# A change to a kernel

A Trainium2 kernel in raw Bass. Each change is traced through the code before it is run; then its result is given, and at the end why.

## The inputs

From the reference program:

~~~python
D_MODEL = 1024
BATCH = 1
SEQ = 1024
DEPTH = 1
DEC_BATCH = 8
DEC_SEQ = 8
PAST_LEN = 1024
PAGE_SIZE = 128
MIX_W = D_MODEL
ATTN_W = MIX_W // 2
POOL_W = MIX_W - ATTN_W
HEAD_DIM = 64
N_HEADS = ATTN_W // HEAD_DIM
N_KV_HEADS = 2
HEADS_PER_KV = N_HEADS // N_KV_HEADS
SCALE = HEAD_DIM ** -0.5
ROT_DIM = HEAD_DIM // 4
ROPE_THETA = 500000.0
CMP_LEN = 32
CMP_STRIDE = 16
CMP_HID = HEAD_DIM
SEL_BLOCK = 64
SEL_TOPN = 16
WINDOW = 512
Q_BLOCK = 128
FORCE_BONUS = 1000.0
POOL_WINDOWS = (2, 4, 8, 16)
N_POOL_GROUPS = len(POOL_WINDOWS)
POOL_CH = POOL_W // N_POOL_GROUPS
POOL_HIST = max(POOL_WINDOWS) - 1
N_MEM = 256
MEM_HEADS = 4
MEM_HEAD_DIM = 128
MEM_W = MEM_HEADS * MEM_HEAD_DIM
D_FF = 4 * D_MODEL
EPS = 1e-6
KV_W = 2 * N_KV_HEADS * HEAD_DIM
IN_SPLITS = (ATTN_W, ATTN_W + KV_W, ATTN_W + 2 * KV_W, ATTN_W + 3 * KV_W, ATTN_W + 3 * KV_W + 3 * N_HEADS)
N_IN = ATTN_W + 3 * KV_W + 3 * N_HEADS + POOL_W
kernel_name = 'nsa_pool_hybrid_decode_step'
~~~

The reference program's inputs, by name, type and shape:

~~~text
x_prompt: float32 [1, 1024, 1024]
x_sample: float32 [8, 8, 1024]
cache_cmp_kv: float32 [1, 80, 128, 2, 2, 64]
cache_sel_kv: float32 [1, 80, 128, 2, 2, 64]
cache_win_kv: float32 [1, 8, 512, 2, 2, 64]
state_pool: float32 [1, 8, 15, 512]
cache_mem_kv: float32 [1, 8, 256, 2, 4, 128]
page_table: int32 [8, 8]
mem_prompt: float32 [1, 256, 1024]
w_in: float32 [1, 1024, 1816]
pe_cmp: float32 [1, 2, 32, 64]
w_cmp1: float32 [1, 2, 2048, 64]
w_cmp2: float32 [1, 2, 64, 64]
w_pool: float32 [1, 4, 128, 128]
g_attn_out: float32 [1, 512]
pool_scale: float32 [1, 512]
w_out: float32 [1, 1024, 1024]
g_norm1: float32 [1, 1024]
g_norm2: float32 [1, 1024]
g_mem: float32 [1, 1024]
w_mq: float32 [1, 1024, 512]
w_mkv: float32 [1, 1024, 1024]
w_mo: float32 [1, 512, 1024]
g_norm3: float32 [1, 1024]
w_up: float32 [1, 1024, 4096]
w_down: float32 [1, 4096, 1024]
g_final: float32 [1024]
~~~

## The kernel

This version passes the check below. Parts that the changes do not touch are left out, as marked.

~~~python
from contextlib import ExitStack
import numpy as np
import concourse.bass as bass
from concourse import mybir
F32 = mybir.dt.float32
F32R = mybir.dt.float32r
I32 = mybir.dt.int32
ALU = mybir.AluOpType
ACT = mybir.ActivationFunctionType
AX = mybir.AxisListType
P = 128
DM = 1024
SEQ = 1024
DB, DT = 8, 8
PAST = 1024
PAGE = 128
# ... lines 17 to 26 left out
NCMP = NCH - 1
# ... lines 28 to 32 left out
EPS = 1e-6
NT = SEQ // P + 1
KC = DM // P
NEG = -1e30
TOK = SEQ + DB * DT
def rows_of(i):
    return P if i < NT - 1 else DB * DT
class Phase:
# ... lines 41 to 43 left out
    def sb(self, name, shape, dt=F32, side=None):
        return self.ctx.enter_context(self.nc.sbuf_tensor(f"{self.tag}_{name}", shape, dt, side=side))
    def ps(self, name, shape):
        return self.ctx.enter_context(self.nc.psum_tensor(f"{self.tag}_{name}", shape, F32))
    def sem(self, name):
        s = self.nc.alloc_semaphore(f"{self.tag}_{name}")
        self.sems.append(s)
        return s
# ... lines 52 to 57 left out
        self.eng, self.sem, self.n = eng, sem, 0
# ... lines 59 to 62 left out
def project(nc, tag, ident, table, t, o, yq, q_rot, x_of, ahead, s_mem, s_kv):
# ... lines 64 to 67 left out
    MEM = NMEM // P
    tiles = [0, n_s] + list(range(1, n_s))
    n = MEM + len(tiles)
    sources = [mem[i] for i in range(MEM)] + [x_of(i) for i in tiles]
    rows = [P] * MEM + [rows_of(i) for i in tiles]
# ... lines 73 to 76 left out
    RAW = 4
# ... lines 78 to 81 left out
    with ExitStack() as ctx:
        ph = Phase(nc, ctx, tag)
# ... lines 84 to 91 left out
        gT = ph.sb("gT", [P, 2, KC])
        stat = ph.sb("stat", [P, 2, n])
# ... lines 94 to 97 left out
        s_w = [ph.sem(f"weight_slot{k}_loaded") for k in range(RAW)]
# ... lines 99 to 107 left out
        s_sum = ph.sem("squares_summed")
        s_ms = ph.sem("mean_square_made")
        s_sd = ph.sem("root_taken")
        s_xn = ph.sem("x_scaled")
        s_tr = ph.sem("x_transposed")
# ... lines 113 to 161 left out
        with nc.Block() as block:
# ... lines 163 to 198 left out
            def _(act):
# ... lines 200 to 202 left out
                def square_sum(j):
# ... lines 204 to 212 left out
                    nc.scalar.activation(yq[0:r, y_of[j], 0:DM], x_t[0:r, j % 2, :], ACT.Square,
                                         accum_out=stat[0:r, 0, j:j + 1]).then_inc(s_sum, 1)
# ... lines 215 to 457 left out
def pool_branch(nc, t, ident, x_of, mT, y_new, w_raw, s_w, s_pool, p_pool, s_st, gain, s_gain):
# ... lines 459 to 463 left out
    with ExitStack() as ctx:
        ph = Phase(nc, ctx, "pool")
# ... lines 466 to 470 left out
        junk = ph.sb("junk", [P, DM])
        gT = ph.sb("gT", [P, KC])
        stat = ph.sb("stat", [P, 4, NT])
# ... lines 474 to 485 left out
        s_c = ph.sem("constants_loaded")
        s_sum = ph.sem("squares_summed")
        s_ms = ph.sem("mean_square_made")
        s_sd = ph.sem("root_taken")
        s_xn = ph.sem("x_scaled")
        s_tr = ph.sem("x_transposed")
# ... lines 492 to 515 left out
        with nc.Block() as block:
# ... lines 517 to 615 left out
            def _(act):
                act.dma_start(gT[:, :], t["g_norm1"][0].rearrange("(c p) -> p c", p=P),
                              allow_slow_non_contiguous=True).then_inc(s_g, 16)
                def square_sum(i):
# ... lines 620 to 626 left out
                    nc.scalar.activation(junk[0:r, :], x_t[0:r, i % XS, :], ACT.Square,
                                         accum_out=stat[0:r, 0, i:i + 1]).then_inc(s_sum, 1)
                    act.wait_ge(s_ms, i + 1)
                    nc.scalar.activation(stat[0:r, 2, i:i + 1], stat[0:r, 1, i:i + 1], ACT.Sqrt).then_inc(s_sd, 1)
                def hi(i):
                    r = rows_of(i)
                    for h in range(2):
                        act.wait_ge(s_tr, 2 * i + h + 1)
                        nc.scalar.copy(xT_hi[:, 4 * h:4 * h + 4, i * P:i * P + r], psT[h][:, :, 0:r]).then_inc(s_th, 1)
                def weight_hi(c):
# ... lines 637 to 639 left out
                    nc.scalar.mul(w_hi[:, c, :], slots[:, c % WS, :], gT[:, c:c + 1]).then_inc(s_hi, 1)
# ... lines 641 to 652 left out
                def write_mix(g):
                    for k, (a, b) in enumerate(cols):
                        n = 3 * groups.index(g) + k
                        act.wait_ge(s_mix, n + 1)
                        nc.scalar.copy(mT[:, g, a:b], psM[n % 2][:, 0:b - a]).then_inc(s_m, 1)
# ... lines 658 to 704 left out
            def _(dve):
                chain = Chain(dve, s_dve)
                def scale_x(i):
                    r = rows_of(i)
                    dve.wait_ge(s_sum, i + 1)
                    nc.vector.tensor_scalar(stat[0:r, 1, i:i + 1], stat[0:r, 0, i:i + 1], 1.0 / DM, EPS,
                                            ALU.mult, ALU.add).then_inc(s_ms, 1)
                    dve.wait_ge(s_sd, i + 1)
# ... lines 713 to 773 left out
                dve.wait_ge(s_c, 48)
# ... lines 775 to 777 left out
CMP_RAW = 3
N_SP = 4
class CompressInputs:
    def __init__(self, nc, ctx, t, table):
        ph = Phase(nc, ctx, "cmpin")
        self.t, self.table = t, table
        self.raw = [ph.sb(f"raw{k}", [P, 4, 2, 2 * NG, HD], side="right") for k in range(CMP_RAW - 1)]
# ... lines 785 to 787 left out
        self.s_raw = [ph.sem(f"pages_slot{k}_loaded") for k in range(CMP_RAW)]
        self.s_raw_act = [ph.sem(f"last_page_slot{k}_loaded") for k in range(CMP_RAW)]
        self.s_raw_pool = [ph.sem(f"late_pages_slot{k}_loaded") for k in range(CMP_RAW)]
        self.s_sel = [ph.sem(f"sample{b}_selected_pages_loaded") for b in range(2)]
        self.phase = ph
        self.s_c = ph.sem("weights_loaded")
        self.s_pl = ph.sem("pe_loaded")
    def load_pages(self, eng, q, pages, loaded):
        cache = self.t["cache_cmp_kv"][0].rearrange("n (p r) u g d -> n p (r u g d)", r=2)
        half = PAGE // 2
        for n in pages:
            page = eng.value_load(self.table[0:1, q * DB + n:q * DB + n + 1], min_val=0, max_val=cache.shape[0] - 1)
            dst = self.raw[q % CMP_RAW][half * (n % 2):half * (n % 2) + half, n // 2].rearrange("p r c d -> p (r c d)")
            eng.dma_start(dst, cache[bass.DynSlice(page, 1)].rearrange("a p f -> (a p) f")
                          ).then_inc(loaded[q % CMP_RAW], 16)
# ... lines 803 to 813 left out
    def load_ahead(self, eng):
        self.load_pages(eng, 0, range(PAST // PAGE), self.s_raw)
        for c in range(2):
            for r in range(2):
                src = self.t["w_cmp1"][0, c].rearrange("(r j p) h -> r p j h", r=2, p=P)[r]
                eng.dma_start(self.w1[:, c, :, r, :], src).then_inc(self.s_c, 16)
            for k in range(2):
                eng.dma_start(self.w2[:, c, k * HD:(k + 1) * HD], self.t["w_cmp2"][0, c]).then_inc(self.s_c, 16)
# ... lines 822 to 825 left out
def compress(nc, t, ident, ahead, o, ck_s, cv_s, ck_hi, ck_lo, cv_p, s_stored, n_stored):
    n_seq = DB + 1
    n_j = STRIDE // 2
    n_pages = PAST // PAGE
    RAW = CMP_RAW
    w1, w2, pe_t, s_raw, s_c, s_pl = ahead.w1, ahead.w2, ahead.pe_t, ahead.s_raw, ahead.s_c, ahead.s_pl
    batches = [range(a, min(a + 2, n_seq)) for a in range(0, n_seq, 2)]
    n_b = len(batches)
    with ExitStack() as ctx:
        ph = Phase(nc, ctx, "cmp")
        ahead.raw.append(ph.sb("raw2", [P, 4, 2, 2 * NG, HD]))
        raw = ahead.raw
        pairs = ph.sb("paired", [P, 2, 4, 2 * NG, 2, HD])
# ... lines 839 to 846 left out
        psT = [ph.ps(f"psT{k}", [P, 4, P]) for k in range(3)]
        psU = [ph.ps(f"psU{k}", [P, 2, NG, 2, NCH]) for k in range(2)]
        psV = [ph.ps(f"psV{k}", [HD, 4, 2 * HD]) for k in range(2)]
        psP = ph.ps("psP", [P, 512])
        psE = psP[0:HD, 256:258]
        out_p = psP[:, 0:256].rearrange("p (a g n) -> p a g n", a=2, g=NG)
        s_pair = ph.sem("columns_paired")
        s_first = ph.sem("first_columns_paired_by_vector")
        s_tr = ph.sem("tile_transposed")
# ... lines 856 to 872 left out
        def paired(q):
            return 4 * (q + 1) - 2
        with nc.Block() as block:
            @block.sync
            def _(sp):
                for q in range(RAW - 1, DB):
# ... lines 879 to 885 stand in the diff
                for b, q in enumerate((DB - 2, DB - 1)):
                    sp.wait_ge(s_pair, paired(q))
                    ahead.load_selected(sp, b)
            @block.gpsimd
# ... lines 890 to 916 stand in the diff
                    for k in range(4):
                        u = 4 * q + k
                        if q == 0 and k >= 2:
                            pe.wait_ge(s_first, k - 1)
                        else:
                            pe.wait_ge(s_pair, u + 1 if q == 0 else u - 1)
                        if u >= 3:
                            pe.wait_ge(s_rl, u - 2)
                        for cg in range(2 * NG):
                            m = nc.tensor.transpose(psT[u % 3][:, cg, :], pairs[:, q % 2, k, cg].rearrange("p r d -> p (r d)"),
                                                    ident[:, :])
                        m.then_inc(s_tr, 1)
# ... lines 929 to 942 left out
                for v in range(n_b):
# ... lines 944 to 946 left out
                    if v == 1:
                        pe.wait_ge(s_c, 16 * 8)
# ... lines 949 to 973 left out
            def _(act):
                def hi(q):
                    v = q // 2
                    for k in range(4):
                        u = 4 * q + k
                        act.wait_ge(s_tr, u + 1)
# ... lines 980 to 984 left out
                def weight_hi(c):
                    act.wait_ge(s_c, 16 * 8)
                    nc.scalar.copy(w1_hi[:, c, :, :], w1[:, c, :, :, :].rearrange("p j r h -> p j (r h)")).then_inc(s_wh, 1)
                def load_last_page(q):
                    if RAW - 1 <= q < DB:
                        if q >= RAW:
                            act.wait_ge(s_pair, paired(q - RAW))
                            act.wait_ge(s_first, 2)
# ... lines 993 to 1030 left out
            def _(dve):
                chain = Chain(dve, s_dve)
                dve.wait_ge(s_raw[0], 16 * n_pages)
                for k in range(2, 4):
                    nc.vector.tensor_copy(pairs[:, 0, k], raw[0][:, k].rearrange("p r c d -> p c r d")).then_inc(s_first, 1)
# ... lines 1036 to 1107 left out
def sample_attention(nc, t, ident, table, ahead, o, yq, q_rot, ck_s, cv_s):
    R = NH * DT
# ... lines 1110 to 1113 left out
    with ExitStack() as ctx:
        ph = Phase(nc, ctx, "smp")
# ... lines 1116 to 1129 left out
        stat = ph.sb("stat", [R2, 2, 16])
# ... lines 1131 to 1138 left out
        s_c = ph.sem("constants_loaded")
# ... lines 1140 to 1203 left out
        with nc.Block() as block:
            def load_pages(eng, first, b, queue_sem):
                if b >= KV:
                    eng.wait_ge(s_o, (b - KV) // 2 + 1)
                for n in range(first, PAST // PAGE, 2):
                    page = eng.value_load(table[0:1, b * DB + n:b * DB + n + 1], min_val=0,
                                          max_val=cache.shape[0] - 1)
                    eng.dma_start(sel_of(b)[:, n, :], cache[bass.DynSlice(page, 1)].rearrange("a p f -> (a p) f")
                                  ).then_inc(queue_sem[b % KV], 16)
# ... lines 1213 to 1499 left out
def prompt_attention(nc, t, ident, yq, q_rot, ck_hi, ck_lo, cv_p, aT):
# ... lines 1501 to 1553 left out
    with ExitStack() as ctx:
        ph = Phase(nc, ctx, "att")
# ... lines 1556 to 1567 left out
        stat = ph.sb("stat", [P, 2 * HPG, 16])
# ... lines 1569 to 1582 left out
        s_c = ph.sem("constants_loaded")
# ... lines 1584 to 1620 left out
        with nc.Block() as block:
# ... lines 1622 to 1663 left out
            def _(pe):
                def product(u, arg):
# ... lines 1666 to 1669 left out
                    rows = NCMP if branch == 2 else P
# ... lines 1671 to 1682 left out
                rows = sample_rows(yq)
# ... lines 1684 to 1759 left out
            def _(act):
                act.wait_ge(s_c, 16)
                nc.scalar.copy(identR[:, :], ident[:, :]).then_inc(s_mr, 1)
# ... lines 1763 to 1766 left out
                for kind, arg in steps():
# ... lines 1768 to 1779 left out
                    elif kind == "sel exp":
# ... lines 1781 to 1786 left out
                        nc.scalar.activation(prob[:, slot, 0:nsel], flatA[:, a0:a0 + nsel], ACT.Exp, bias=stat[:, slot, 1:2],
                                             accum_out=stat[:, slot, 5:6]).then_inc(s_ea, 1)
                    elif kind == "win exp":
# ... lines 1790 to 1797 left out
                        nc.scalar.activation(prob[:, slot, P_CMP0:P_COLS], flatB[:, b1:b1 + NCH], ACT.Exp,
                                             bias=stat[:, slot, 0:1], accum_out=stat[:, slot, 4:5]).then_inc(s_eb, 1)
# ... lines 1800 to 1814 left out
            def _(dve):
# ... lines 1816 to 1824 left out
                nc.vector.reciprocal(flat_gate, flat_gate).then_inc(s_g, 1)
                dve.wait_ge(s_g, 1)
                for kind, arg in steps():
# ... lines 1828 to 1865 left out
                    elif kind == "scale":
# ... lines 1867 to 1873 left out
                        chain(nc.vector.reciprocal(st[:, 8:11], st[:, 4:7]))
# ... lines 1875 to 1887 left out
                    elif kind == "drain":
                        u = arg[0]
                        i, g = units[u]
                        dve.wait_ge(s_oc, u + 1)
                        halves = psO[:, :, :].rearrange("p (m e) t -> p e m t", e=2)
# ... lines 1893 to 1899 stand in the diff
        w_lo = ph.sb("w_lo", [P, KC, DM], F32R)
        ones = ph.sb("ones", [P, 1])
        sq = ph.sb("sq", [P, 2, KC, P])
        both = ph.sb("both", [P, 2, 2, P])
        low = ph.sb("low", [DB * DT, 2, 2, 512])
        mixg = ph.sb("mixg", [P, KC, P])
        m_hi = ph.sb("m_hi", [P, 2, KC, P], F32R)
# ... lines 1907 to 1912 stand in the diff
        s_one = ph.sem("ones_written")
        s_x = ph.sem("x_loaded")
        s_sq = ph.sem("squares_made")
        s_pair = ph.sem("square_slices_paired")
# ... lines 1917 to 1919 left out
        s_ms = ph.sem("mean_squares_made")
        s_sd = ph.sem("roots_taken")
        s_mg = ph.sem("gain_applied")
        s_mh = ph.sem("mix_hi_made")
# ... lines 1924 to 1929 stand in the diff
        def rows(j):
            return rows_of(tiles[j])
        def cols(j):
            return slice(tiles[j] * P, tiles[j] * P + rows(j))
        with nc.Block() as block:
            @block.sync
            def _(sp):
                for j in range(NT):
                    sp.dma_start(x[0:rows(j), tiles[j], :], x_of(tiles[j])).then_inc(s_x, 16)
                flat = raw[:, :, :].rearrange("p c n -> p (c n)")
                sp.wait_ge(s_hi, KC // 2)
                sp.wait_ge(s_lo, KC // 2)
                sp.dma_start(flat[:, 0:KC * AW].rearrange("p (c n) -> p c n", c=KC),
                             t["w_mq"][0].rearrange("(c p) n -> p c n", p=P)).then_inc(s_next[0], 16)
                sp.wait_ge(s_hi, KC)
                sp.wait_ge(s_lo, KC)
                sp.dma_start(flat[:, KC * AW:2 * KC * AW].rearrange("p (c n) -> p c n", c=MH),
                             t["w_mo"][0].rearrange("(c p) n -> p c n", p=P)).then_inc(s_next[1], 16)
                sp.wait_ge(s_pool_stored, 16 * (DB + 2))
# ... lines 1949 to 1954 stand in the diff
                    parts = sq[:, j % 2, :, 0:r].rearrange("p (k e f) t -> p k e f t", k=2, e=2)
                    nc.gpsimd.tensor_tensor(parts[:, :, 0], parts[:, :, 0], parts[:, :, 1], ALU.add).then_inc(s_pair, 1)
                    pool.wait_ge(s_pair, j + 1)
                    if j >= 2:
                        pool.wait_ge(s_n, j - 1)
                    nc.gpsimd.tensor_tensor(both[:, j % 2, :, 0:r], parts[:, :, 0, 0], parts[:, :, 0, 1],
                                            ALU.add).then_inc(s_both, 1)
            @block.tensor
            def _(pe):
                def sums(j):
                    r = rows(j)
                    pe.wait_ge(s_both, j + 1)
                    if j >= 2:
                        pe.wait_ge(s_ms, j - 1)
# ... lines 1969 to 1972 left out
                for j in range(NT):
                    r = rows(j)
# ... lines 1975 to 1982 left out
                    for h, c in order:
                        if j and c == 0:
                            pe.wait_ge(s_y, 2 * (j - 1) + h + 1)
# ... lines 1986 to 2009 left out
            def _(act):
                def squares(j):
                    r = rows(j)
                    if j >= 2:
                        act.wait_ge(s_both, j - 1)
                    nc.scalar.activation(sq[:, j % 2, 0:4, 0:r], aT[:, :, cols(j)], ACT.Square)
                    nc.scalar.activation(sq[:, j % 2, 4:8, 0:r], mT[:, :, cols(j)], ACT.Square).then_inc(s_sq, 1)
                def hi(j):
                    r = rows(j)
                    act.wait_ge(s_mg, j + 1)
# ... lines 2020 to 2025 stand in the diff
                    if c == 0:
                        hi(0)
                    if c == 2:
                        squares(0)
                for j in range(NT):
                    r = rows(j)
# ... lines 2032 to 2034 left out
                    act.wait_ge(s_ms, j + 1)
                    nc.scalar.activation(stat[0:r, j, 2:4], stat[0:r, j, 0:2], ACT.Sqrt).then_inc(s_sd, 1)
                    if j == SAMPLE:
                        for h in range(2):
                            act.wait_ge(s_mm, 2 * j + h + 1)
# ... lines 2040 to 2045 stand in the diff
                def gains(j):
                    r = rows(j)
                    if j:
                        dve.wait_ge(s_ml, j)
                    for k, src in enumerate((aT, mT)):
                        g = gT[:, 4 * k:4 * k + 4].unsqueeze(2).broadcast_to([P, 4, r])
                        m = nc.vector.tensor_tensor(mixg[:, 4 * k:4 * k + 4, 0:r], src[:, :, cols(j)], g, ALU.mult)
                    m.then_inc(s_mg, 1)
                def lo(j):
                    r = rows(j)
# ... lines 2056 to 2059 left out
                dve.wait_ge(s_c, 32)
                gains(0)
                for c in range(KC):
# ... lines 2063 to 2065 left out
                    nc.vector.tensor_tensor(w_lo[:, c, :], raw[:, c, :], w_hi[:, c, :].bitcast(F32),
                                            ALU.subtract).then_inc(s_lo, 1)
                dve.wait_ge(s_x, 16 * NT)
                for j in range(NT):
                    r = rows(j)
                    if j + 1 < NT:
                        gains(j + 1)
                        lo(j + 1)
                    dve.wait_ge(s_n, j + 1)
                    nc.vector.tensor_scalar(stat[0:r, j, 0:2], psN[j % 2][0:r, :], 1.0 / AW, EPS, ALU.mult,
# ... lines 2076 to 2081 stand in the diff
                            dve.wait_ge(s_low, h + 1)
                            for k in range(2):
                                chain(nc.vector.scalar_tensor_tensor(xh, low[:, h, k, :], stat[0:r, j, 4 + k:5 + k], xh,
                                                                     ALU.mult, ALU.add))
                        dve.wait_ge(s_mm, 2 * j + h + 1)
                        chain(nc.vector.scalar_tensor_tensor(xh, acc[0][h][0:r, :], stat[0:r, j, 4:5], xh, ALU.mult,
                                                             ALU.add))
                        nc.vector.scalar_tensor_tensor(xh, acc[1][h][0:r, :], stat[0:r, j, 5:6], xh, ALU.mult,
                                                       ALU.add).then_inc(s_y, 1)
class MlpInputs:
    FIRST = 3
    def __init__(self, nc, shared, stat):
        self.g_3 = shared[:, 0:DM]
        self.junk = shared[:, DM:2 * DM]
# ... lines 2096 to 2102 stand in the diff
    R = MH * DT
    MEM = 2
    r_s = DB * DT
    n_prompt = NT - 1
    tiles = [i_s] + list(range(n_prompt))
    with ExitStack() as ctx:
        ph = Phase(nc, ctx, "cross")
        wq_hi = ph.sb("wq_hi", [P, KC, AW], F32R)
        wq_lo = ph.sb("wq_lo", [P, KC, AW], F32R)
        wo_hi = ph.sb("wo_hi", [P, MH, DM], F32R)
        wo_lo = ph.sb("wo_lo", [P, MH, DM], F32R)
        gT = ph.sb("gT", [P, KC])
# ... lines 2115 to 2121 stand in the diff
        mem_p = shared[:, 4 * DM:6 * DM].rearrange("p (k n) -> p k n", k=n_kb)
        kT_hi = ph.sb("kT_hi", [P, n_kb, MH, P], F32R)
        kT_lo = ph.sb("kT_lo", [P, n_kb, MH, P], F32R)
        qm = ph.sb("qm", [P, AW])
# ... lines 2126 to 2135 left out
        psT = [ph.ps(f"psT{k}", [P, 4, P]) for k in range(2)]
        psQ = ph.ps("psQ", [P, 512])
        psS = ph.ps("psS", [P, MH, NMEM])
        psO = ph.ps("psO", [P, 4, P])
        psY = ph.ps("psY", [P, 512])
        psH = ph.ps("psH", [P, 512])
# ... lines 2142 to 2150 left out
        s_sum = ph.sem("squares_summed")
        s_ms = ph.sem("mean_square_made")
        s_sd = ph.sem("root_taken")
        s_xn = ph.sem("x_scaled")
        s_tr = ph.sem("x_transposed")
# ... lines 2156 to 2171 left out
        s_y = ph.sem("products_made")
# ... lines 2173 to 2192 left out
        with nc.Block() as block:
            @block.sync
            def _(sp):
# ... lines 2196 to 2207 left out
                sp.dma_start(mlp_in.g_3, t["g_norm3"].broadcast_to([P, DM])).then_inc(mlp_in.s_g, 16)
# ... lines 2209 to 2212 left out
            def _(pe):
                def x_transposes(p):
# ... lines 2215 to 2220 left out
                    for c in range(KC):
                        m = nc.tensor.transpose(psT[c // 4][:, c % 4, 0:r], xs[0:r, c * P:(c + 1) * P], ident[0:r, 0:r])
                        if c % 4 == 3:
                            m.then_inc(s_tr, 1)
# ... lines 2225 to 2268 left out
                def back(j, half):
# ... lines 2270 to 2279 left out
                    m.then_inc(s_y, 1)
# ... lines 2281 to 2310 left out
                for kb in range(n_kb):
                    for h in range(MH):
                        m = nc.tensor.transpose(psT[kb][:, h, :], mem_p[:, kb, h * MD:(h + 1) * MD], ident[:, :])
# ... lines 2314 to 2345 left out
            def _(act):
                def norm(p):
                    i = tiles[p]
                    r = rows_of(i)
                    if p:
# ... lines 2351 to 2357 stand in the diff
                    for h in range(2):
                        act.wait_ge(s_tr, 2 * p + h + 1)
                        if p:
                            act.wait_ge(s_q, p)
                        nc.scalar.copy(xT_hi[:, 4 * h:4 * h + 4, 0:r], psT[h][:, :, 0:r]).then_inc(s_th, 1)
                def q_copy(p):
                    r = rows_of(tiles[p])
# ... lines 2365 to 2373 left out
                def weight_hi(c):
                    src, whi, _ = weights[c]
                    act.wait_ge(s_raw[c // KC], 16)
                    if c < KC:
                        act.wait_ge(s_g, 16)
                        nc.scalar.mul(whi, src, gT[:, c:c + 1]).then_inc(s_hi, 1)
                    else:
                        nc.scalar.copy(whi, src).then_inc(s_hi, 1)
                def o_hi(j, r, src):
# ... lines 2383 to 2393 stand in the diff
                    nc.scalar.copy(kT_hi[:, kb], psT[kb][:, :, :]).then_inc(s_mh, 1)
                x_hi(1)
# ... lines 2396 to 2402 stand in the diff
                    act.wait_ge(s_m, j + 1)
                    for h in range(MH):
                        nc.scalar.activation(prob[:, h, :], psS[:, h, :], ACT.Exp, bias=sm[:, j % 2, 1, h:h + 1],
                                             scale=scale, accum_out=sm[:, j % 2, 2, h:h + 1]).then_inc(s_e, 1)
# ... lines 2407 to 2413 stand in the diff
                    for kb in range(n_kb):
                        act.wait_ge(s_pt, n_kb * j + kb + 1)
                        nc.scalar.copy(pT[:, kb], psT[kb][:, :, :]).then_inc(s_pc, 1)
# ... lines 2417 to 2424 left out
                    nc.scalar.activation(prob_s[:, :], psH[0:R, 0:NMEM], ACT.Exp, bias=sm_s[:, j % 2, 1:2],
                                         scale=scale, accum_out=sm_s[:, j % 2, 2:3]).then_inc(s_se, 1)
                    if j + 3 < NT:
                        x_hi(j + 3)
                def first_squares(i):
# ... lines 2430 to 2432 left out
                    nc.scalar.activation(mlp_in.junk, x[:, i, :], ACT.Square,
                                         accum_out=mlp_in.stat[:, 0, i, 0:1]).then_inc(s_fs, 1)
# ... lines 2435 to 2443 left out
                nc.scalar.activation(mlp_in.stat[:, 0, 0:mlp_in.FIRST, 2], mlp_in.stat[:, 0, 0:mlp_in.FIRST, 1], ACT.Sqrt
                                     ).then_inc(s_fr, 1)
            @block.vector
            def _(dve):
                chain = Chain(dve, s_dve)
# ... lines 2449 to 2459 stand in the diff
                    for h in range(2):
                        dve.wait_ge(s_th, 2 * p + h + 1)
                        nc.vector.tensor_tensor(xT_lo[:, 4 * h:4 * h + 4, 0:r], psT[h][:, :, 0:r],
                                                xT_hi[:, 4 * h:4 * h + 4, 0:r].bitcast(F32), ALU.subtract).then_inc(s_tl, 1)
# ... lines 2464 to 2467 left out
                def add_y(j, half):
                    r = rows_of(j)
                    dve.wait_ge(s_y, 2 * j + half + 1)
                    xh = x[0:r, j, 512 * half:512 * half + 512]
                    nc.vector.tensor_tensor(xh, psY[0:r, :], xh, ALU.add).then_inc(s_x, 1)
                def weight_lo(c):
                    src, whi, wlo = weights[c]
                    dve.wait_ge(s_hi, c + 1)
                    if c < KC:
                        nc.vector.scalar_tensor_tensor(wlo, src, gT[:, c:c + 1], whi.bitcast(F32), ALU.mult,
# ... lines 2478 to 2488 left out
                def sample_scale(b):
                    st = sm_s[:, b % 2]
                    dve.wait_ge(s_se, b + 1)
                    chain(nc.vector.reciprocal(st[:, 3:4], st[:, 2:3]))
                    nc.vector.tensor_scalar(prob_s[:, :], prob_s[:, :], st[:, 3:4], None, ALU.mult).then_inc(s_sp, 1)
                norm(0)
# ... lines 2495 to 2498 left out
                norm(1)
# ... lines 2500 to 2539 left out
                dve.wait_ge(s_fs, mlp_in.FIRST)
                first = mlp_in.stat[:, 0, 0:mlp_in.FIRST]
                nc.vector.tensor_scalar(first[:, :, 1], first[:, :, 0], 1.0 / DM, EPS, ALU.mult, ALU.add).then_inc(s_fm, 1)
# ... lines 2543 to 2545 left out
                dve.wait_ge(mlp_in.s_g, 16)
# ... lines 2547 to 2561 left out
def mlp(nc, t, ident, x, y_of, s_st, up_raw, dn_raw, s_r, mlp_in):
# ... lines 2563 to 2568 left out
    with ExitStack() as ctx:
        ph = Phase(nc, ctx, "mlp")
        g_3, xs, junk, stat = mlp_in.g_3, mlp_in.xs, mlp_in.junk, mlp_in.stat
# ... lines 2572 to 2590 left out
        s_sum = ph.sem("squares_summed")
        s_ms = ph.sem("mean_square_made")
        s_sd = ph.sem("root_taken")
        s_xn = ph.sem("x_scaled")
        s_tr = ph.sem("half_tile_transposed")
# ... lines 2596 to 2605 left out
        s_y = ph.sem("y_ready")
# ... lines 2607 to 2612 left out
        def rows(i):
            return rows_of(order[i])
# ... lines 2615 to 2664 left out
        with nc.Block() as block:
            @block.sync
            def _(sp):
# ... lines 2668 to 2683 left out
                sp.wait_ge(s_y, n_y + 1)
                sp.dma_start(y_of(b), x[:, b, :]).then_inc(s_sl, 16)
                for h in range(2):
                    sp.wait_ge(s_y, n_y + 2 + h)
# ... lines 2688 to 2690 left out
            def _(pool):
# ... lines 2692 to 2694 left out
                for i in range(groups[LAST][0]):
                    pool.wait_ge(s_y, i + 1)
                    pool.dma_start(y_of(order[i]), x[0:rows(i), order[i], :]).then_inc(s_st, 16)
# ... lines 2698 to 2769 left out
            def _(act):
                n_s = n_t = 0
                def norm(which, i):
                    r = rows(i)
                    if n_s:
                        act.wait_ge(s_sum, n_s)
                    nc.scalar.activation(junk[0:r, :], x[0:r, order[i], :], ACT.Square,
                                         accum_out=stat[0:r, which, order[i], 0:1]).then_inc(s_sum, 1)
                    act.wait_ge(s_ms, n_s + 1)
                    nc.scalar.activation(stat[0:r, which, order[i], 2:3], stat[0:r, which, order[i], 1:2], ACT.Sqrt).then_inc(s_sd, 1)
# ... lines 2780 to 2808 left out
                for kind, arg, n in plan:
# ... lines 2810 to 2839 left out
                    elif kind == "tail":
                        def last_square(i):
                            act.wait_ge(s_acc, 2 * (i + 1))
                            act.wait_ge(s_sum, n_s + i - groups[LAST][0])
                            nc.scalar.activation(junk[:, :], x[:, order[i], :], ACT.Square,
                                                 accum_out=stat[:, 1, order[i], 0:1]).then_inc(s_sum, 1)
                        def last_root(i):
                            act.wait_ge(s_ms, n_s + i - groups[LAST][0] + 1)
                            nc.scalar.activation(stat[:, 1, order[i], 2:3], stat[:, 1, order[i], 1:2], ACT.Sqrt).then_inc(s_sd, 1)
# ... lines 2849 to 2856 left out
            def _(dve):
                chain = Chain(dve, s_dve)
                n_s = n_t = 0
                def rms(which, i):
                    r = rows(i)
                    st = stat[0:r, which, order[i]]
                    dve.wait_ge(s_sum, n_s + 1)
                    nc.vector.tensor_scalar(st[:, 1:2], st[:, 0:1], 1.0 / DM, EPS, ALU.mult, ALU.add).then_inc(s_ms, 1)
                    dve.wait_ge(s_sd, n_s + 1)
# ... lines 2866 to 2898 left out
                for kind, arg, n in plan:
                    if kind == "norm":
# ... lines 2901 to 2908 left out
                        dve.wait_ge(s_tr, 2 * (i - 1))
# ... lines 2910 to 2927 left out
                    elif kind == "end":
                        g = arg[0]
                        for k, i in enumerate(groups[g]):
                            r = rows(i)
                            for half in range(2):
# ... lines 2933 to 2938 left out
                                nc.vector.tensor_tensor(xh, acc[k][half][0:r, :], xh, ALU.add).then_inc(s_acc, 1)
                    elif kind == "tail":
                        def last_add(k):
                            i = groups[LAST][k]
                            dve.wait_ge(s_tile, k + 1)
                            for half in range(2):
                                xh = x[:, order[i], 512 * half:512 * half + 512]
                                nc.vector.tensor_tensor(xh, acc[k][half][:, :], xh, ALU.add).then_inc(s_acc, 1)
                        def last_mean(k):
                            st = stat[:, 1, order[groups[LAST][k]]]
                            dve.wait_ge(s_sum, n_s + k + 1)
                            nc.vector.tensor_scalar(st[:, 1:2], st[:, 0:1], 1.0 / DM, EPS, ALU.mult, ALU.add).then_inc(s_ms, 1)
                        def last_factor(k):
                            st = stat[:, 1, order[groups[LAST][k]]]
                            dve.wait_ge(s_sd, n_s + k + 1)
                            nc.vector.reciprocal(st[:, 3:4], st[:, 2:3]).then_inc(s_f, 1)
                        def last_scale(k, c0, c1):
                            i = order[groups[LAST][k]]
                            dve.wait_ge(s_f, k + 1)
                            nc.vector.scalar_tensor_tensor(x[:, i, c0:c1], x[:, i, c0:c1], stat[:, 1, i, 3:4], g_last[:, c0:c1],
                                                           ALU.mult, ALU.mult).then_inc(s_y, 1)
# ... lines 2960 to 2971 left out
                    else:
# ... lines 2973 to 2977 left out
                        nc.vector.scalar_tensor_tensor(x[0:r, order[i], :], x[0:r, order[i], :], f, g_last[0:r, :], ALU.mult,
                                                       ALU.mult).then_inc(s_y, 1)
# ... lines 2980 to 3023 left out
def build(nc, t, o):
    with ExitStack() as ctx:
        top = Phase(nc, ctx, "top")
        stored = [nc.alloc_semaphore(f"{tag}_outputs_stored") for tag in ("memory", "poolin", "qkv", "mlp")]
        x_p = t["x_prompt"].rearrange("a (i p) d -> (a i) p d", p=P)
        x_s = t["x_sample"].rearrange("b t d -> (b t) d")
        ident = top.sb("ident", [P, P])
        table = top.sb("table", [1, DB * DB], I32)
        def x_of(i):
            return x_p[i] if i < NT - 1 else x_s
        mix_scope = top.ctx.enter_context(ExitStack())
        mixed = Phase(nc, mix_scope, "mixed")
        yq_scope = top.ctx.enter_context(ExitStack())
# ... lines 3037 to 3039 left out
        ahead_scope = top.ctx.enter_context(ExitStack())
        cmp_in = CompressInputs(nc, ahead_scope, t, table)
        n_kv_stores = project(nc, "qkv", ident, table, t, o, yq, q_rot, x_of, cmp_in.load_ahead, stored[0], stored[2])
        with ExitStack() as c3:
# ... lines 3044 to 3047 left out
            with ExitStack() as c4:
# ... lines 3049 to 3051 left out
                compress(nc, t, ident, cmp_in, o, ck_s, cv_s, ck_hi, ck_lo, cv_p, stored[2], n_kv_stores)
                sample_attention(nc, t, ident, table, cmp_in, o, yq, q_rot, ck_s, cv_s)
                ahead_scope.close()
            aT = mixed.sb("aT", [P, 4, TOK], side="right")
            prompt_attention(nc, t, ident, yq, q_rot, ck_hi, ck_lo, cv_p, aT)
        yq_scope.close()
        mT = mixed.sb("mT", [P, 4, TOK], side="right")
        w_out_raw = top.sb("w_out_raw", [P, KC, DM])
        s_cross_w = [nc.alloc_semaphore(f"cross_{name}_weights_loaded") for name in ("q", "output")]
        s_mlp_w = [nc.alloc_semaphore(f"mlp_raw_loaded_{name}") for name in ("even", "odd")]
        s_w_out = [mixed.sem(f"w_out_slice{c}_loaded") for c in range(KC)]
        gain = mixed.sb("gain", [P, KC], side="right")
        s_gain = mixed.sem("gains_loaded")
# ... lines 3065 to 3071 stand in the diff
        mlp_in = MlpInputs(nc, shared, top.sb("mlp_stat", [P, 2, NT, 4]))
# ... lines 3073 to 3079 stand in the diff
def kernel(**inputs):
    import concourse.bacc as _bacc
    from concourse.bass_utils import run_bass_kernel_spmd as _run
    nc = _bacc.Bacc("TRN2", target_bir_lowering=False, num_devices=1)
# ... lines 3084 to 3091 left out
~~~

## The check

Each version is built for the chip and then run in the instruction-level simulator with its race detector on. The run must end, and the outputs must be finite and agree with the reference within bounds. A version can fail by a data race, a semaphore race, a deadlock, NaN or inf, wrong values, a read of memory that it has not written, or a refusal by the build. The simulator fills memory that was never written with NaN and refuses most reads of bytes that still belong to an earlier tile.

## Change 1, to the kernel above

~~~diff
--- before.py
+++ after.py
@@ -879,7 +879,7 @@
                     if q >= RAW:
                         sp.wait_ge(s_pair, paired(q - RAW))
                         sp.wait_ge(s_first, 2)
-                    ahead.load_pages(sp, q, range(N_SP), s_raw)
+                    ahead.load_pages(sp, q, range(N_SP if q >= RAW else n_pages - 1), s_raw)
                 sp.wait_ge(s_pair, paired(DB - RAW))
                 sp.wait_ge(s_stored, 16 * n_stored)
                 sp.dma_start(raw[DB % RAW][:, :, :, :, :].rearrange("p k r c d -> p k (r c d)"), own).then_inc(s_raw[DB % RAW], 16)
@@ -890,27 +890,25 @@
             def _(pool):
                 n = PAST // PAGE
                 for q in range(n_seq):
-                    if q == 1:
-                        ahead.load_pages(pool, RAW - 1, range(N_SP, n - 1), ahead.s_raw_pool)
                     by_sp, by_pool, by_act = 0, 0, 0
                     for s in range(q % RAW, q + 1, RAW):
-                        by_sp += 1 if s == DB else n if s < RAW - 1 else N_SP
-                        by_pool += 0 if s == DB or s < RAW - 1 else n - 1 - N_SP
+                        by_sp += 1 if s == DB else n if s < RAW - 1 else n - 1 if s == RAW - 1 else N_SP
+                        by_pool += 0 if s == DB or s < RAW else n - 1 - N_SP
                         by_act += 0 if s == DB or s < RAW - 1 else 1
                     pool.wait_ge(s_raw[q % RAW], 16 * by_sp)
                     if by_pool:
                         pool.wait_ge(ahead.s_raw_pool[q % RAW], 16 * by_pool)
+                    if by_act:
                         pool.wait_ge(ahead.s_raw_act[q % RAW], 16 * by_act)
                     for k in range(4 if q else 2):
                         if q >= 2:
                             pool.wait_ge(s_tr, 4 * (q - 2) + k + 1)
                         nc.gpsimd.tensor_copy(pairs[:, q % 2, k], raw[q % RAW][:, k].rearrange("p r c d -> p c r d")
                                               ).then_inc(s_pair, 1)
-                    if q + RAW < DB:
-                        pool.wait_ge(s_pair, paired(q))
-                        if q == 0:
-                            pool.wait_ge(s_first, 2)
-                        ahead.load_pages(pool, q + RAW, range(N_SP, n - 1), ahead.s_raw_pool)
+                    if 1 <= q and q - 1 + RAW < DB:
+                        pool.wait_ge(s_pair, paired(q - 1))
+                        pool.wait_ge(s_first, 2)
+                        ahead.load_pages(pool, q - 1 + RAW, range(N_SP, n - 1), ahead.s_raw_pool)
             @block.tensor
             def _(pe):
                 def transposes(q):
@@ -1893,7 +1891,7 @@
                         dst = aT[:, 2 * g:2 * g + 2, i * P:(i + 1) * P]
                         nc.vector.tensor_tensor(dst[0:HD], halves[0:HD, 0], other[0:HD], ALU.add)
                         nc.vector.tensor_tensor(dst[HD:P], halves[HD:P, 1], other[HD:P], ALU.add).then_inc(s_od, 1)
-def mix_out(nc, t, x_of, aT, mT, x, raw, s_w, gT, s_c, s_next, s_pool_stored):
+def mix_out(nc, t, x_of, aT, mT, x, raw, s_w, gT, s_c, s_next, s_pool_stored, nstat):
     with ExitStack() as ctx:
         ph = Phase(nc, ctx, "out")
         w_hi = ph.sb("w_hi", [P, KC, DM], F32R)
@@ -1907,6 +1905,7 @@
         m_lo = ph.sb("m_lo", [P, 2, KC, P], F32R)
         stat = ph.sb("stat", [P, NT, 6])
         acc = [[ph.ps(f"acc{k}{h}", [P, 512]) for h in range(2)] for k in range(2)]
+        junk = ph.ps("junk", [P, DM])
         psN = [ph.ps(f"psN{k}", [P, 2]) for k in range(2)]
         s_hi = ph.sem("weight_hi_made")
         s_lo = ph.sem("weight_lo_made")
@@ -1924,6 +1923,10 @@
         s_ml = ph.sem("mix_lo_made")
         s_mm = ph.sem("half_multiplied")
         s_y = ph.sem("half_added")
+        s_ns = ph.sem("output_squares_summed")
+        s_nz = ph.sem("output_sums_preset")
+        s_nm = ph.sem("output_mean_squares_made")
+        s_nr = ph.sem("output_roots_taken")
         s_dve = ph.sem("vector_chain")
         tiles = [0, NT - 1] + list(range(1, NT - 1))
         SAMPLE = 1
@@ -1949,6 +1952,7 @@
             @block.gpsimd
             def _(pool):
                 nc.gpsimd.memset(ones[:, :], 1.0).then_inc(s_one, 1)
+                nc.gpsimd.memset(nstat[:, :, 0:1], 1.0).then_inc(s_nz, 1)
                 for j in range(NT):
                     r = rows(j)
                     pool.wait_ge(s_sq, j + 1)
@@ -2020,6 +2024,14 @@
                     if j >= 2:
                         act.wait_ge(s_mm, 2 * (j - 1))
                     nc.scalar.copy(m_hi[:, j % 2, :, 0:r], mixg[:, :, 0:r]).then_inc(s_mh, 1)
+                def output_sum(j):
+                    r = rows(j)
+                    act.wait_ge(s_y, 2 * (j + 1))
+                    act.wait_ge(s_nz, 1)
+                    if j:
+                        act.wait_ge(s_ns, j)
+                    nc.scalar.activation(junk[0:r, :], x[0:r, tiles[j], :], ACT.Square,
+                                         accum_out=nstat[0:r, tiles[j], 0:1]).then_inc(s_ns, 1)
                 for c in range(KC):
                     act.wait_ge(s_w[c], 16)
                     nc.scalar.copy(w_hi[:, c, :], raw[:, c, :]).then_inc(s_hi, 1)
@@ -2040,6 +2052,10 @@
                             for k in range(2):
                                 m = nc.scalar.copy(low[:, h, k, :], acc[k][h][r:2 * r, :])
                             m.then_inc(s_low, 1)
+                    if j:
+                        output_sum(j - 1)
+                act.wait_ge(s_nm, 1)
+                nc.scalar.activation(nstat[:, :, 2:3], nstat[:, :, 1:2], ACT.Sqrt).then_inc(s_nr, 1)
             @block.vector
             def _(dve):
                 chain = Chain(dve, s_dve)
@@ -2076,6 +2092,12 @@
                                             ALU.add).then_inc(s_ms, 1)
                     dve.wait_ge(s_sd, j + 1)
                     chain(nc.vector.reciprocal(stat[0:r, j, 4:6], stat[0:r, j, 2:4]))
+                    if j == NT - 1:
+                        dve.wait_ge(s_ns, NT - 1)
+                        nc.vector.tensor_scalar(nstat[:, :, 1:2], nstat[:, :, 0:1], 1.0 / DM, EPS, ALU.mult, ALU.add
+                                                ).then_inc(s_nm, 1)
+                        dve.wait_ge(s_nr, 1)
+                        chain(nc.vector.reciprocal(nstat[:, :, 3:4], nstat[:, :, 2:3]))
                     for h in range(2):
                         xh = x[0:r, tiles[j], 512 * h:512 * h + 512]
                         if j == SAMPLE:
@@ -2096,7 +2118,7 @@
         self.xs = shared[:, 4 * DM:6 * DM].rearrange("p (k n) -> p k n", k=2)
         self.stat = stat
         self.s_g = nc.alloc_semaphore("mlp_gain_loaded")
-def cross_attention(nc, t, ident, o, x, raw, s_raw, mlp_loads, shared, mlp_in):
+def cross_attention(nc, t, ident, o, x, raw, s_raw, mlp_loads, shared, mlp_in, stat):
     scale = MD ** -0.5
     n_kb = NMEM // P
     i_s = NT - 1
@@ -2115,7 +2137,6 @@
         xs = ph.sb("xs", [P, DM])
         xT_hi = ph.sb("xT_hi", [P, KC, P], F32R)
         xT_lo = ph.sb("xT_lo", [P, KC, P], F32R)
-        stat = ph.sb("stat", [P, NT, 4])
         sm = ph.sb("sm", [P, 2, 4, MH])
         sm_s = ph.sb("sm_s", [R, 2, 4])
         mem = shared[:, 0:4 * DM].rearrange("p (m k n) -> p m k n", m=MEM, k=n_kb)
@@ -2351,7 +2372,7 @@
                         act.wait_ge(s_tr, 2 * p)
                     nc.scalar.activation(xs[0:r, :], x[0:r, i, :], ACT.Square,
                                          accum_out=stat[0:r, i, 0:1]).then_inc(s_sum, 1)
-                    act.wait_ge(s_ms, p + 1)
+                    act.wait_ge(s_ms, 1)
                     nc.scalar.activation(stat[0:r, i, 2:3], stat[0:r, i, 1:2], ACT.Sqrt).then_inc(s_sd, 1)
                 def x_hi(p):
                     r = rows_of(tiles[p])
@@ -2383,11 +2404,9 @@
                     if j:
                         act.wait_ge(s_y, 2 * j)
                     nc.scalar.copy(oT_hi[:, :, 0:r], src).then_inc(s_oh, 1)
-                norm(0)
                 x_hi(0)
                 for c in range(KC):
                     weight_hi(c)
-                norm(1)
                 q_copy(0)
                 for kb in range(n_kb):
                     act.wait_ge(s_mt, kb + 1)
@@ -2396,7 +2415,6 @@
                 for c in range(KC, len(weights)):
                     weight_hi(c)
                 q_copy(1)
-                norm(2)
                 q_hi(1)
                 x_hi(2)
                 for j in range(n_prompt):
@@ -2407,7 +2425,7 @@
                     for kb in range(n_kb):
                         act.wait_ge(s_kt, n_kb * j + kb + 1)
                         nc.scalar.copy(kT_s[:, kb], psT[kb][:, :, :]).then_inc(s_kc, 1)
-                    if j + 3 < NT:
+                    if j + 3 == NT - 1:
                         norm(j + 3)
                     if j + 2 < NT:
                         q_copy(j + 2)
@@ -2449,11 +2467,14 @@
                 def norm(p):
                     i = tiles[p]
                     r = rows_of(i)
-                    dve.wait_ge(s_sum, p + 1)
-                    nc.vector.tensor_scalar(stat[0:r, i, 1:2], stat[0:r, i, 0:1], 1.0 / DM, EPS, ALU.mult,
-                                            ALU.add).then_inc(s_ms, 1)
-                    dve.wait_ge(s_sd, p + 1)
-                    chain(nc.vector.reciprocal(stat[0:r, i, 3:4], stat[0:r, i, 2:3]))
+                    if p:
+                        dve.wait_ge(s_tr, 2 * p)
+                    if p == NT - 1:
+                        dve.wait_ge(s_sum, 1)
+                        nc.vector.tensor_scalar(stat[0:r, i, 1:2], stat[0:r, i, 0:1], 1.0 / DM, EPS, ALU.mult,
+                                                ALU.add).then_inc(s_ms, 1)
+                        dve.wait_ge(s_sd, 1)
+                        chain(nc.vector.reciprocal(stat[0:r, i, 3:4], stat[0:r, i, 2:3]))
                     nc.vector.tensor_scalar(xs[0:r, :], x[0:r, i, :], stat[0:r, i, 3:4], None, ALU.mult).then_inc(s_xn, 1)
                 def x_lo(p):
                     r = rows_of(tiles[p])
@@ -3065,7 +3086,8 @@
         y_new = mixed.sb("y_new", [HIST + DB * DT, PW], side="right")
         pool_branch(nc, t, ident, x_of, mT, y_new, w_out_raw, s_w_out, o["s_pool"][0], o["p_pool"][0, 0], stored[1], gain, s_gain)
         x = top.sb("x", [P, NT, DM])
-        mix_out(nc, t, x_of, aT, mT, x, w_out_raw, s_w_out, gain, s_gain, s_cross_w, stored[1])
+        nstat = top.sb("cross_stat", [P, NT, 4])
+        mix_out(nc, t, x_of, aT, mT, x, w_out_raw, s_w_out, gain, s_gain, s_cross_w, stored[1], nstat)
         mix_scope.close()
         up_raw, dn_raw = mlp_raw(w_out_raw)
         shared = top.sb("shared", [P, 6 * DM])
@@ -3073,7 +3095,7 @@
         def first_mlp_loads(eng):
             for k in range(2):
                 mlp_load(eng, t, up_raw, dn_raw, s_mlp_w, 0, k)
-        cross_attention(nc, t, ident, o, x, w_out_raw, s_cross_w, first_mlp_loads, shared, mlp_in)
+        cross_attention(nc, t, ident, o, x, w_out_raw, s_cross_w, first_mlp_loads, shared, mlp_in, nstat)
         y_p = o["y_prompt"].rearrange("a (i p) d -> (a i) p d", p=P)
         y_s = o["y_sample"].rearrange("b t d -> (b t) d")
         mlp(nc, t, ident, x, lambda i: y_p[i] if i < NT - 1 else y_s, stored[3], up_raw, dn_raw, s_mlp_w, mlp_in)
~~~

### Trace

1. The diff, hunk by hunk:
 - Compress, `sync`: the page range for sequence 2 grows from 4 to 7 pages (`s_raw[2]`).
 - Compress, `gpsimd`: the sequence-2 load is dropped, the counts change, `if by_act` is separated, and later loads are issued one trip later.
 - `mix_out`: gains `nstat`, a two-bank PSUM `junk`, four semaphores, a Pool memset, `output_sum` and a root on ACT, and a mean and reciprocal on DVE.
 - `cross_attention`: `stat` now comes from outside; ACT `norm` runs only for p = 8; DVE `norm` waits on `s_tr`.
 - `build`: allocates `cross_stat` [P, 9, 4] after `x`.

2. Page counts, with n = 8, RAW = 3, N_SP = 4, DB = 8. SP issues pages 0..6 for q = 2 and 0..3 for q = 3..7. Pool now issues pages 4..6 under `1 <= q and q - 1 + RAW < DB`, so trips q = 1..5 load sequences 3..7. The last page is loaded for `RAW - 1 <= q < DB`, that is 2..7.
 - q = 2: by_sp 7, by_pool 0, by_act 1.
 - q = 3: by_sp 8+4, by_pool 3, by_act 1.
 - q = 5: by_sp 7+4, by_pool 3, by_act 2.
 - q = 8: by_sp 7+4+1, by_pool 3, by_act 2.
 Every count equals the DMAs issued. Sequence 2 has no Pool pages, and its last page is still waited for because `if by_act` now stands alone.

3. Does Pool wait for a load it has not issued? Sequence 3 is issued at the end of trip 1 and waited for in trip 3; sequence 7 is issued in trip 5 and waited for in trip 7. Is a slot overwritten early? Sequence 5 in slot 2 is loaded in trip 3 after `s_pair` >= paired(2) = 10, which is 2+4+4 copies; SP waits for the same value. Sequence 3 needs slot 0 free: paired(0) = 2 plus `s_first` >= 2. Are two rounds mixed on one semaphore? Pool waited for all 7 increments on `s_raw[2]` before its copies raised `s_pair` to 10, and only then does SP start the next round. These close on the printed waits.

4. PSUM in `mix_out`: `acc` is 4 banks, `junk` 1024 fp32 = 2 banks, and `psN` at most 2, so 8 in all even with one bank per tensor. Since `junk` follows four whole banks it covers whole banks and shares none. Only ACT writes it, with 4-byte elements, which ScalarE may write to PSUM. Successive writes are ordered by `act.wait_ge(s_ns, j)`. It is never read.

5. SBUF in `mix_out`, bytes per partition, from printed shapes: ident 512, table 256, w_out_raw 32768, x 36864, nstat 144, aT and mT 34816, y_new 2048, gain 32, w_hi and w_lo 65536, ones 4, sq 8192, both 2048, low 8192, mixg 4096, m_hi and m_lo 16384, stat 216. The total is 212108. The Trainium skill's SBUF page gives 224 KiB less 16 KiB scratch, about 212,800, leaving about 700. Rounding small tensors to 32 bytes costs tens of bytes. It fits; tensors on left-out lines that might still be live are not countable. In the cross phase the 144 bytes merely move.

6. Who writes `nstat` before reading? Pool's memset covers column 0 on all partitions and tiles. ACT waits for `s_nz` >= 1 before its first accumulation, so the memset cannot land over a sum. `output_sum(j - 1)` runs for j = 1..8, covering tiles[0..7] = 0, 8, 1..6. Tile 7 keeps 1.0, as do rows 64..127 of the sample tile, so mean, root and reciprocal read written, positive data. Columns 1, 2 and 3 are then written whole. DVE waits `s_ns` >= 8, and ACT's sums followed `s_nz`, so the memset is ordered before DVE's read too.

7. Does `output_sum` deadlock? In trip j, before `output_sum(j - 1)`, ACT first waits `s_ms` >= j + 1. DVE increments that in its trip j, after it has issued both final adds of j - 1. Hence `s_y` >= 2j will be met without further ACT work. At j = 1 the `low` copies precede `output_sum(0)`, so DVE's `s_low` wait is satisfied. At j = 8 DVE gets `s_sd` = 9, then waits `s_ns` >= 8; ACT's last sum needs `s_y` = 16, the adds of j = 7, already issued. ACT then waits `s_nm`, takes the root, and DVE waits `s_nr`. The chain is linear.

8. Does the sum read finished `x`? `s_y` >= 2(j+1) is met only after the last add of both halves of tile j. DVE is the only printed incrementer, and later adds touch other tiles. The last DVE reciprocal is wrapped in `chain`, and the next phase is another block.

9. Cross order is `[8, 0..7]`, so p = 8 is tile 7, exactly the missing sum. ACT calls `norm` once, when `j + 3 == NT - 1`, j = 5, so totals of `s_sum`, `s_ms` and `s_sd` are 1 and the waits for 1 match. For p = 0..7 DVE uses column 3 of tiles 8, 0..6, all made in `mix_out`. For p = 0 it reads rows 0..63 of tile 8, which have real sums.

10. Could `xs` now be overwritten while PE reads it? ACT formerly held that order with its `s_tr` wait. DVE now has `if p: dve.wait_ge(s_tr, 2 * p)`, and each `x_transposes` raises `s_tr` by 2, at c = 3 and c = 7. At p = 1 the value is 2, at p = 8 it is 16. PE finishes matmuls in program order by the skill's TensorE page, so the two increments cover all eight reads. At p = 8 ACT's square also writes `xs`; it waits `s_tr` >= 16, and DVE scales only after `s_sum` >= 1.

11. Does moving the wait make a cycle? Before, DVE waited for ACT's sum, which itself waited for `s_tr` >= 2p, so the new DVE wait is already implied by the old one. `x_hi(0)` needs PE's transposes, which need DVE `norm(0)`, now without waits.

12. Did the removed ACT norms order anything else? Printed ACT steps carry their own waits: `x_hi` on `s_tr` and `s_q`, the copies on `s_mt`, `s_kt`, `s_pt`, the exponentials into `prob` on `s_m`. The waits inside `q_copy` and `q_hi` are on left-out lines, and no printed line shows a dependence on the removed norms. `add_y` waits on `s_y` before it writes `x`, and ACT's read of tile 7 precedes its scaling through `s_sum`.

13. Forecast: no printed line yields a fault. The riskiest new access is DVE's overwrite of `xs`, closed by `dve.wait_ge(s_tr, 2 * p)`; next is the whole-column read of `nstat`, closed by the memset, `s_nz` and `s_ns`. Remaining doubt lies in the narrow SBUF margin and ordering on left-out lines. A pass is expected.

Verdict before the run: it passes the check (chance of passing: 84 in 100).

### Result

The version passed the check. It also gave the right result on a Trainium2 chip.

## Why change 1 passed

A near version failed with a data race:

~~~text
RaceCondition: Single-core race (core 0)
READ(cmp_raw2) without proper synchronization with prior op WRITE(cmp_raw2) that updates cmpin_last_page_slot2_loaded to 16, but this READ only waited on cmpin_last_page_slot2_loaded >= 0. The prior op is SDMA packets on HWDGE queue of Activation (qActDynamicHW) engines 0,1,2,3,4,5,6,7,8,9,10,11,12,13,14,15 (#2 on engine 0).
[cut]
~~~

From that version to this one:

~~~diff
--- before.py
+++ after.py
@@ -899,4 +899,5 @@
                     if by_pool:
                         pool.wait_ge(ahead.s_raw_pool[q % RAW], 16 * by_pool)
+                    if by_act:
                         pool.wait_ge(ahead.s_raw_act[q % RAW], 16 * by_act)
                     for k in range(4 if q else 2):
~~~

The easiest place to break was sequence 2's wait for its last page. SP now loads its pages 0 to 6, so `by_pool += 0 if s == DB or s < RAW else n - 1 - N_SP` gives by_pool = 0 in trip 2. `by_act += 0 if s == DB or s < RAW - 1 else 1` still gives 1, because `load_last_page` covers `RAW - 1 <= q < DB`. The line `if by_act:` keeps Pool's wait on `ahead.s_raw_act[q % RAW]` alive there.

The near version lacks that line, so the wait falls under `if by_pool:` and is skipped at q = 2. Its message fits: a read of `cmp_raw2` that waited on `cmpin_last_page_slot2_loaded` only for >= 0, after an Activation-queue DMA that raises it to 16. The reader is likely Pool's `tensor_copy` into `pairs`; the message does not name it.

In the earlier kernel the same wait under `if by_pool:` was safe, since Pool loaded 3 pages of sequence 2 and by_pool was 3.

The deciding rule comes from the code and the message, with support from the Trainium skill's DMA page: data has landed only once the full 16 has arrived. Waiting on SP's own DMAs says nothing about ACT's.

The trace in hindsight. The forecast was right. Step 2 decided it: it found by_sp 7, by_pool 0 and by_act 1 at q = 2, and saw that the last page is still waited for because `if by_act` stands alone. The near run confirms that this is the line that matters.



Step 2 took the issue of the last page from the printed range in `load_last_page`; its DMA line is left out. Step 5's recount gives 212108 bytes, about 700 below the limit, with left-out tensors uncounted; the build's acceptance settles that doubt. Step 7's "first waits" and step 12's unseen lines of `q_copy` and `q_hi` rested on left-out code; the simulator's pass settles them for the simulator, and the right result on the chip was seen in its own run.

To carry over. When a load moves from one queue to another and its count on the old queue can become zero, check that the waits nested under that count's `if` and guarding other queues' loads into the same slot still run.
